# A change to a kernel

A Trainium2 kernel in raw Bass. Each change is traced through the code before it is run; then its result is given, and at the end why.

## The inputs

From the reference program:

~~~python
D_MODEL = 1024
BATCH = 1
SEQ = 256
DEPTH = 1
ATT_HEADS = 8
ATT_KV_HEADS = 2
ATT_HEAD_DIM = 64
ATT_GROUP = ATT_HEADS // ATT_KV_HEADS
WINDOW = 128
ATT_BLOCK = 128
RET_HEADS = 4
RET_KEY_DIM = 128
RET_VAL_DIM = 256
RET_CHUNK = 128
D_FF = -(-8 * D_MODEL // (3 * 256)) * 256
EPS = 1e-6
ATT_Q_W = ATT_HEADS * ATT_HEAD_DIM
ATT_KV_W = ATT_KV_HEADS * ATT_HEAD_DIM
RET_QK_W = RET_HEADS * RET_KEY_DIM
RET_V_W = RET_HEADS * RET_VAL_DIM
IN_WIDTHS = (ATT_Q_W, ATT_KV_W, ATT_KV_W, RET_QK_W, RET_QK_W, RET_V_W, RET_V_W, D_MODEL, D_MODEL)
D_IN = sum(IN_WIDTHS)
CHUNK = 64
MIX_A_WIDTH = D_MODEL // 2
MIX_B_WIDTH = D_MODEL - MIX_A_WIDTH
A_GROUPS = 8
A_GROUP_DIM = MIX_A_WIDTH // A_GROUPS
A_BLOCK = 128
B_HEADS = 8
B_HEAD_DIM = MIX_B_WIDTH // B_HEADS
B_LEFT_CHUNKS = 8
B_BAND = (B_LEFT_CHUNKS + 1) * CHUNK
REL_CLIP = 128
PEER_HEADS = 8
PEER_NKEYS = 128
PEER_EXPERTS = PEER_NKEYS * PEER_NKEYS
PEER_QDIM = 256
PEER_HALF = PEER_QDIM // 2
PEER_TOPK = 16
def setup_inputs(seed=0):
    out = dict(first_inputs(seed))
    for name, value in second_inputs(seed + 1).items():
        if name != "x":
            out[name + "_2"] = value
    return out
def setup_inputs(seed=0):
    import zlib
    import numpy as np
    out = dict(_drawn_inputs(seed))
    spreads = {}
    factors = {'norm_mix': 3.041,
     'att_sinks': 9.862,
     'ret_gn_gain': 6.869,
     'norm_ffn': 3.694,
     'ln_mix_g_2': 3.991,
     'gmlp_norm_g_2': 20.04,
     'q_norm_g_2': 8.0,
     'k_norm_g_2': 8.0,
     'rel_bias_2': 22.477,
     'ln_ffn_g_2': 64.0,
     'gmlp_b_s_2': 3.485}
    for name, (base, spread) in spreads.items():
        noise = np.random.default_rng([zlib.crc32(name.encode()), seed]).standard_normal(out[name].shape)
        drawn = base * np.exp(spread * noise) if base else spread * noise
        out[name] = __import__('jax').numpy.asarray(drawn.astype(out[name].dtype))
    for name, factor in factors.items():
        out[name] = (out[name] * factor).astype(out[name].dtype)
    return out
~~~

## The kernel

This version passes the check below. Parts that the changes do not touch are left out, as marked.

~~~python
import math
from contextlib import ExitStack
import concourse.bass as bass
from concourse import mybir
def two_block_kernel(
    nc, x, x_t, w_in, att_sinks, w_att_o, w_ret_o, w_out, norm_ffn, w_gate, w_up, w_down,
    final_norm, seam_cols, w_in_2, gmlp_norm_g_2, gmlp_ws_t, rel_bias_2,
    w_out_2, ln_ffn_g_2, peer_w_query_2, peer_keys_t, peer_uv, out,
):
    f32, f32r, u32 = mybir.dt.float32, mybir.dt.float32r, mybir.dt.uint32
    ALU, ACT, AX = mybir.AluOpType, mybir.ActivationFunctionType, mybir.AxisListType
    ds = bass.ds
    P = 128
    S, D = x.shape[1], x.shape[2]
    TB = S // P
    KD = D // P
# ... lines 17 to 22 left out
    IN2 = w_in_2.shape[2]
    HALF = D // 2
# ... lines 25 to 27 left out
    CHUNK = 512
# ... lines 29 to 36 left out
    N_FF = FF // 256
    assert N_FF == C_DOWN - C_FF == C_IN2 - C_DOWN
    def numbered(*groups):
        at, first = 0, {}
        for name, count in groups:
            first[name] = at
            at += count
# ... lines 44 to 57 stand in the diff
    HEAD_Q = CHUNK // 2
    M_SECOND = C_OUT2 + 1
    RIGHT_FILLED, LEFT_FILLED = C_OUT2 + 1, C_OUT2 + 2
    FILLED_FIRST, FILLED_SECOND = C_OUT2 + 3, C_OUT2 + 4
    FREED_OUT2 = [(C_OUT2 + 1) // 2 + 1, C_OUT2 // 2 + 1]
    FREED_SECOND = [FREED_OUT2[1] + 2, FREED_OUT2[1] + 1]
    SCORE_JOBS = [(0, 0, 4), (0, 4, 4), (1, 0, 2), (1, 4, 2), (1, 2, 2), (1, 6, 2)]
    PAIRS = HEADS // 2
    FIRST_HEADS, LAST_HEADS = (0, 1, 4, 5), (2, 3, 6, 7)
    PROBS_AT = {(b, h0 + h): 4 * n + h * (b + 1) for n, (b, h0, hn) in enumerate(SCORE_JOBS) for h in range(hn)}
    G_RET, G_BS, G_Q, G_K, G_MIX, G_COLS = 0, 8, 16, 17, 18, 32
# ... lines 69 to 75 left out
    with ctx:
# ... lines 77 to 80 left out
        RAW, BIG, ARENA = 4 * 2048, TB * IN1 + 512, 12288
        AT_RAW = 0
        AT_BIG = AT_RAW + RAW
        AT_ARENA = AT_BIG + BIG
        AT_SPARE = AT_ARENA + ARENA
        AT_LATE = AT_SPARE + 2 * D
# ... lines 87 to 90 left out
        ctx.enter_context(nc.sbuf_tensor("slab", [P, SLAB], f32))
        def at(name, offset, shape, dt=f32):
            return nc.alloc_sbuf_tensor_at(name, shape, dt, offset=slab_at + 4 * offset)
        x_sb = sb("x_sb", [P, TB, D])
        hT = [sb("hT_hi", [P, KD, S], f32r), sb("hT_lo", [P, KD, S], f32r)]
        gains_xT = sb("gains_xT", [P, G_COLS + TB * D])
        gains = gains_xT[:, 0:G_COLS]
# ... lines 98 to 105 stand in the diff
        uv_at = [AT_BIG, AT_W + 4096, AT_W + 6144, AT_BIG + 6144, AT_ARENA + 8192, AT_SPARE, AT_BIG + 10240, AT_ARENA + 2048]
        uv_ring = [at(f"uv_ring{i}", uv_at[i], [P, 2 * D]) for i in range(RING)]
        proj = at("proj", AT_BIG, [P, TB, IN1])
        proj2 = at("proj2", AT_BIG, [P, TB, IN2])
        ffn_row = at("ffn_row", AT_BIG + 2048, [P, D])
        rel_toep = at("rel_toep", AT_BIG + TB * IN2, [P, HEADS, 256])
        final_row = at("final_row", AT_BIG + 7168, [P, D])
        peer_row = at("peer_row", AT_BIG + 10240, [P, D])
        gate_row = at("gate_row", AT_BIG + 11264, [P, HALF])
        junk = at("junk", AT_ARENA, [P, 8, CHUNK])
        probs_of = [at("probs0", AT_ARENA, [P, HEADS, P])[:], at("probs1", AT_ARENA + 1024, [P, HEADS, 2 * P])[:]]
        probs_t = at("probs_t", AT_ARENA + 3072, [P, 24, P])
        qT = at("qT", AT_ARENA + 6144, [P, PAIRS, S])
        kT = at("kT", AT_ARENA + 8192, [P, S])
        ret_qk = at("ret_qk", AT_ARENA + 8704, [P, RH, 2, S])
        attT = [at("attT_hi", AT_ARENA + 10752, [P, 4, S], f32r), at("attT_lo", AT_ARENA, [P, 4, S], f32r)]
        ret_s = xn[:, 0, :].rearrange("p (h c i) -> p h c i", h=RH, c=TB)
        state = xn[:, 1, :].rearrange("p (h v) -> p h v", h=RH)
        ffT = [at("ffT_hi", AT_ARENA, [P, 22, S], f32r), at("ffT_lo", AT_ARENA + 22 * S, [P, 22, S], f32r)]
        ff_rows = xn[:, 0, :].rearrange("p (a b n) -> p a b n", a=2, b=TB)
        ff_silu = xn[:, 1, :].rearrange("p (a b n) -> p a b n", a=2, b=TB)
        kT2 = at("kT2", AT_ARENA + 8192, [P, PAIRS, S])
        sq = at("sq", AT_ARENA + 10240, [P, 2, TB, HALF])
        qp = at("qp", AT_ARENA, [P, TB, CHUNK])
        qpT = at("qpT", AT_ARENA + 1024, [P, 4, S])
        out2_split = [[at(f"out2_{name}{q}", place, [P, 1024], f32r) for q, place in enumerate(places)] for name, places in (
            ("hi", (AT_BIG + 7168, AT_SPARE, AT_BIG + 5120, AT_BIG + 6144)),
            ("lo", (AT_ARENA + 8192, AT_ARENA + 9216, AT_ARENA, AT_SPARE + 1024)))]
        first_split = [[at(f"first_{name}{q}", place, [P, 2, HEAD_Q], f32r) for q, place in enumerate(places)] for name, places in (
            ("hi", (AT_EXTRA, AT_ARENA + 6656, AT_ARENA + 7168, AT_ARENA + 7680)),
            ("lo", (AT_ARENA + 3072, AT_ARENA + 3584, AT_BIG + 11264, AT_BIG + 11776)))]
        keys_t = at("keys_t", AT_ARENA + 10240, [P, HP, P])
        peer_sc = at("peer_sc", AT_ARENA + 4096, [P, TB * PEER_HEADS, 2 * P])
# ... lines 139 to 164 left out
        bn = at("bn", AT_LATE, [P, TB * RH, 6])
        mv = at("mv", AT_LATE + 64, [P, TB * RH, 2])
        T = AT_BIG + 8192
        tk_work = at("tk_work", T, [P, 2 * P])
        tk_rest = at("tk_rest", T + 256, [P, 2 * P])
        cand = at("cand", T + 512, [P, TOPK * TOPK])
        cand_rest = at("cand_rest", T + 768, [P, TOPK * TOPK])
# ... lines 172 to 177 stand in the diff
        tk_ix = at("tk_ix", T + 1344, [P, 2, TOPK], u32)
        tk_ixf = at("tk_ixf", T + 1376, [P, 2, TOPK])
        pos = at("pos", T + 1408, [P, TOPK], u32)
        pos_ij = at("pos_ij", T + 1424, [P, 2, TOPK], u32)
        pos_f = at("pos_f", T + 1456, [P, 2, TOPK])
        picked = at("picked", T + 1488, [P, 2, TOPK])
        eidx_f = at("eidx_f", T + 1520, [P, TOPK])
        ROW = AT_BIG + 5120
        best = [sb("best0", [P, TOPK]), at("best1", ROW, [P, TOPK])]
        g_exp, g_soft, hid, hid_g, wgt = [[at(f"{name}{i}", ROW + TOPK * (1 + 2 * n + i), [P, TOPK]) for i in range(2)]
                                          for n, name in enumerate(("g_exp", "g_soft", "hid", "hid_g", "wgt"))]
        neg_best, g_sum = [[at(f"{name}{i}", ROW + 256 + 16 * n + 8 * i, [P, 1]) for i in range(2)] for n, name in enumerate(("neg_best", "g_sum"))]
# ... lines 190 to 206 left out
        third_landed, fourth_landed = [sem(f"third_landed{q}") for q in range(4)], [sem(f"fourth_landed{q}") for q in range(4)]
# ... lines 208 to 211 left out
        tr_filled = sem("tr_filled")
        tr_out = [sem("tr_out0"), sem("tr_out1")]
        mm_filled = sem("mm_filled")
# ... lines 215 to 224 left out
        gate_v_ready, gated_ready, qk_normed = sem("gate_v_ready"), sem("gated_ready"), sem("qk_normed")
# ... lines 226 to 256 left out
        def first_raw(k):
            return raw[:, 0, k // 4, (k % 4) * CHUNK:(k % 4 + 1) * CHUNK]
        block = ctx.enter_context(nc.Block())
        def landed(c):
            ffn_so_far = len([k for k in range(C_FF, C_DOWN) if k % 2 == c % 2 and k <= c])
            return 16 * (c // 2 + 1) + 16 * ffn_so_far
        def query_raw(n, q, cols):
# ... lines 264 to 270 stand in the diff
                return w_split[0][:, q, i * CHUNK:(i + 1) * CHUNK].rearrange("p (k n) -> p k n", k=2)
            return w_split[0][:, q, :].rearrange("p (k n) -> p k n", k=2) if i else query_hi_at[:, q]
        FIRST_COLS = slice(0, HEAD_Q)
        QUERY_COLS = [slice(HEAD_Q, CHUNK)] + 3 * [slice(0, CHUNK)]
        def score_at(b, head):
            return head if b else head + 2 if head >= 6 else 10 + head
        def job_of(name, n):
            return (n % 2, n // 2) if name in NORM else (n // 2, n % 2)
        SQUARES = numbered(("norm1", 4), ("norm2", 4), ("final", 8), ("gate", 2), ("norm4", 4))
        ALL_SQUARES = SQUARES["norm4"] + 4
        IN2_COLS = [D, D + CHUNK, HALF, 2 * D, 0]
        @block.sync
        def _(sp):
            def load_x(b):
                sp.dma_start(x_sb[:, b, :], x[0, b * P:(b + 1) * P, :]).then_inc(x_landed[b], 16)
            def load_xt(piece, k, n):
                cols = slice(G_COLS + k * S if k else 0, G_COLS + (k + n) * S)
                sp.dma_start(gains_xT[:, cols], x_t[:, cols]).then_inc(xt_landed[piece], 16)
            def load_first(k):
                sp.dma_start(first_raw(k), w_in[0, k * P:(k + 1) * P, 0:CHUNK]).then_inc(first_landed[k], 16)
# ... lines 291 to 297 left out
            def half_free(c, half):
                if not (isinstance(c, int) and c < 2):
                    sp.wait_ge(lo_ready, (c - 2) * 4 + (2 * half + 2))
            def load(c, par, w, at, k_tiles=KD, width=CHUNK, halves=range(2)):
                kh = k_tiles // 2
                for half in halves:
                    half_free(c, half)
                    sp.dma_start(raw[:, par, half, 0:kh * width].rearrange("p (k n) -> p k n", k=kh),
                                 w.rearrange("(k p) n -> p k n", p=P)[:, half * kh:(half + 1) * kh, ds(at, width)]).then_inc(w_landed[par][half], 16)
            def load_ff(c, par, at):
                for half in range(2):
                    half_free(c, half)
                    dst = raw[:, par, half, :].rearrange("p (k n) -> p k n", k=KD // 2)
                    for off, w in ((0, w_gate[0]), (256, w_up[0])):
                        sp.dma_start(dst[:, :, off:off + 256], w.rearrange("(k p) n -> p k n", p=P)[:, half * 4:half * 4 + 4, ds(at, 256)]
                                     ).then_inc(w_landed[par][half], 16)
            def load_down(c, par, kk):
                for half in range(2):
                    half_free(c, half)
                    sp.dma_start(raw[:, par, half, 0:D].unsqueeze(1),
# ... lines 318 to 323 left out
            with sp.Fori(0, 5) as i:
# ... lines 325 to 332 left out
            with sp.Fori(0, 5) as i:
# ... lines 334 to 337 left out
            with sp.Fori(0, 5) as i:
# ... lines 339 to 344 left out
            def load_query(n, half):
                sp.dma_start(raw[:, (C_QUERY + n) % 2, half, :].rearrange("p (k n) -> p k n", k=KD // 2),
                             peer_w_query_2[0].rearrange("(k p) n -> p k n", p=P)[:, half * 4:half * 4 + 4, n * CHUNK:(n + 1) * CHUNK]
                             ).then_inc(w_landed[(C_QUERY + n) % 2][half], 16)
            def load_quarter(n, q, quarter_landed):
                sp.dma_start(query_raw(n, q, slice(0, CHUNK)),
                             peer_w_query_2[0].rearrange("(k p) n -> p k n", p=P)[:, 2 * q:2 * q + 2, n * CHUNK:(n + 1) * CHUNK]
                             ).then_inc(quarter_landed[q], 16)
            for q in range(4):
                load_quarter(2, q, third_landed)
            for half in range(2):
                sp.wait_ge(out2_lo_ready, 2 * half + 2)
                load_query(0, half)
# ... lines 358 to 367 stand in the diff
            for i, n in enumerate((1, 0)):
                sp.wait_ge(out_ready, i + 2)
                sp.dma_start(out[0, P:2 * P, n * CHUNK:(n + 1) * CHUNK], xn[:, 1, n * CHUNK:(n + 1) * CHUNK]).then_inc(stored, 16)
            sp.wait_ge(stored, 16 * 3)
        @block.gpsimd
        def _(pool):
# ... lines 374 to 396 left out
            pool.wait_ge(tr_filled, TR["merged"] + 4)
# ... lines 398 to 408 left out
            def gather(k, par, width=2 * D):
# ... lines 410 to 414 left out
            for k in range(TOPK):
                pool.wait_ge(row_free, k + 1)
                if k == 0:
                    pool.wait_ge(mm_filled, MM["o_band_1"] + 1)
# ... lines 419 to 440 left out
            for k in range(TOPK):
                pool.wait_ge(row_free, LAST * TOPK + k + 1)
                gather(k, 1, 2 * D if k < APART else D)
            for k in range(APART, TOPK):
                nc.gpsimd.indirect_dma_start(
                    out=uv_ring[k % RING][:, D:2 * D], out_offset=None, in_=peer_uv,
                    element_offset=D, in_offset=bass.IndirectOffsetOnAxis(ap=expert[1][:, k:k + 1], axis=0),
                ).then_inc(v_landed[k - APART], 16)
        @block.scalar
        def _(act):
# ... lines 451 to 455 left out
                    if q < 3:
                        act.wait_ge(w_used, prev * 3 + (q + 1))
                    else:
                        act.wait_ge(g_filled[1], prev + 1)
                    nc.scalar.activation(w_split[0][:, q, 0:n], raw[:, par, q // 2, (q % 2) * n:(q % 2 + 1) * n], ACT.Copy).then_inc(hi_ready, 1)
            def hi_at(c, **kw):
# ... lines 462 to 468 stand in the diff
            def scaled(name, n):
                act.wait_ge(scale_ready, SCALES[name] + n)
            def residual_in(c, b):
                act.wait_ge(g_free[2 * (c % 2) + b], c // 2 + 1)
            def root_of(name, b):
                act.wait_ge(var_ready, RS[name] + b + 1)
# ... lines 475 to 495 left out
            def tr_out_copy(n, dst, rows=P, scale=1.0, tiles=4):
                act.wait_ge(tr_filled, n + 1)
# ... lines 498 to 501 left out
            def hi_columns(name, jobs=range(4), dst=hT[0], gain=None):
                for n in jobs:
                    half, b = job_of(name, n)
                    t = TR[name] + n
                    act.wait_ge(tr_filled, t + 1)
                    if gain is None:
# ... lines 508 to 514 left out
            def values_hi(b):
                m = MM[f"o_band_{b}"]
                act.wait_ge(g_filled[b], C_IN2 + 5)
                act.wait_ge(mm_filled, m + 1)
                nc.scalar.activation(hT[0][:, 4:8, b * P:(b + 1) * P], mmb[m % 2][:].rearrange("p (k t) -> p k t", k=4), ACT.Copy).then_inc(tr_hi, 1)
            def one_hi_columns(name, half, b):
                t = TR[name]
                act.wait_ge(tr_filled, t + 1)
                nc.scalar.activation(hT[0][:, 4 * half:4 * half + 4, b * P:(b + 1) * P], trb[t % 2][:].rearrange("p (k t) -> p k t", k=4),
                                     ACT.Copy).then_inc(tr_hi, 1)
            def norm_behind(name, c):
# ... lines 526 to 529 left out
                squares(0, 1)
# ... lines 531 to 533 left out
                squares(1, 1)
# ... lines 535 to 544 left out
            for b in range(TB):
                act.wait_ge(x_landed[b], 16)
                for half in range(2):
                    squares(b, half)
# ... lines 549 to 616 left out
            for b in range(TB):
                residual_in(C_OUT, b)
                squares(b, 0)
# ... lines 620 to 626 left out
            def ff_hi(f, par):
                p = (TR["ff"] + par) % 2
                act.wait_ge(tr_filled, f + (TR["ff"] + 1))
# ... lines 630 to 659 left out
            def squares_of(b, half, at, ready, count):
                act.wait_ge(ready, count)
                nc.scalar.activation(junk[:, at + 2 * b + half, :], x_sb[:, b, half * CHUNK:(half + 1) * CHUNK], ACT.Square,
                                     scale=D ** -0.5, accum_out=ss[:, at + 2 * b + half:at + 2 * b + half + 1]).then_inc(squared, 1)
# ... lines 664 to 690 left out
            def key_columns(b):
                tr_out_copy(TR["qk_band"] + 2 * b + 1, kT2[:, :, b * P:(b + 1) * P], scale=gains[:, G_K:G_K + 1])
            def qk_squares(n):
                for b in range(TB):
                    act.wait_ge(g_free[2 * n + b], (C_IN2 + n) // 2 + 1)
                    nc.scalar.activation(sq[:, n, b, :], proj2[:, b, IN2_COLS[n]:IN2_COLS[n] + CHUNK], ACT.Square).then_inc(qk_squared, 1)
# ... lines 697 to 707 left out
            for b in range(TB):
                act.wait_ge(g_free[b], (C_IN2 + 2) // 2 + 1)
                nc.scalar.activation(xn[:, b, 0:HALF], proj2[:, b, HALF:D], ACT.Square, accum_out=ss[:, b:b + 1]).then_inc(squared, 1)
# ... lines 711 to 714 left out
            root("gate", TB)
# ... lines 716 to 718 left out
            def probs_columns(jobs):
                for n in jobs:
                    tr_out_copy(P_BAND[n], probs_t[:, 4 * n:4 * n + 4, :])
            def gmlp_u(b):
                tile_out(C_IN2 + 4, 0, b, proj2[:, b, 0:HALF], ACT.Gelu_apprx_tanh, scale=scales[:, SC_IN2 + b:SC_IN2 + b + 1])
# ... lines 724 to 733 left out
            def query_hi(n, quarters):
                for q in quarters:
                    if n < 2:
                        act.wait_ge(w_landed[(C_QUERY + n) % 2][q // 2], landed(C_QUERY + n))
                    else:
                        act.wait_ge((third_landed if n == 2 else fourth_landed)[q], 16)
# ... lines 740 to 746 left out
            out2_hi((0, 1))
            probs_columns((0, 1))
            softmax_exp(2, 1, FIRST_HEADS)
            for n in (4, 5):
                act.wait_ge(mm_out[(MM["s_band"] + n) % 2], (MM["s_band"] + n) // 2 + 1)
            out2_hi((2,))
            values_hi(0)
# ... lines 754 to 780 stand in the diff
                scaled("norm4", 1)
                act.wait_ge(g_filled[0], FILLED_FIRST)
                nc.scalar.activation(first_row[:], gemm[2][:, 0:HEAD_Q], ACT.Copy, scale=query_scale(0)).then_inc(g_free[2], 1)
                t = TR["first_q"]
                act.wait_ge(tr_filled, t + 1)
                nc.scalar.activation(first_t[:], trb[t % 2][:, 0:2 * P].rearrange("p (k t) -> p k t", k=2), ACT.Copy).then_inc(tr_out[t % 2], 1)
            def second_out():
                act.wait_ge(g_filled[0], FILLED_SECOND)
                nc.scalar.activation(qp[:, 0, HEAD_Q:CHUNK], gemm[2][:, HEAD_Q:CHUNK], ACT.Copy, scale=query_scale(0)).then_inc(g_free[2], 1)
            def second_columns():
                t = TR["second_q"]
                act.wait_ge(tr_filled, t + 1)
                nc.scalar.activation(qpT[:, 2:4, 0:P], trb[t % 2][:, 0:2 * P].rearrange("p (k t) -> p k t", k=2), ACT.Copy).then_inc(tr_out[t % 2], 1)
            def second_scores():
                m = MM["second_s"]
# ... lines 796 to 803 left out
            def query_score(n, b):
                return MM["s_0_1"] if n == 0 else MM[f"s_{n}"] + b
            def query_columns(n, b):
                tr_out_copy(query_turn(n, b), qpT[:, :, b * P:(b + 1) * P])
            def scores_out(n, b):
                at = score_at(b, 2 * n)
                mm_out_copy(query_score(n, b), peer_sc[:, at:at + 2, :].rearrange("p n k -> p (n k)"))
            def best_exp(n, par):
# ... lines 812 to 824 stand in the diff
            nc.scalar.preload_act_table(ACT.Exp)
            second_columns()
            best_exp(0, 0)
            nc.scalar.preload_act_table(ACT.Gelu_apprx_tanh)
            second_scores()
            def weigh(n, par, b, exp_next=True, after={}):
# ... lines 831 to 868 left out
        def _(dve):
# ... lines 870 to 879 left out
            def lo_columns(name, jobs=range(4), gain=None):
                for n in jobs:
# ... lines 882 to 884 left out
                    if gain is None:
# ... lines 886 to 894 left out
            def one_lo_columns(name, half, b):
                t = TR[name]
                dve.wait_ge(tr_hi, SPLIT[name] + 1)
                cols = slice(b * P, (b + 1) * P)
                V.tensor_tensor(hT[1][:, 4 * half:4 * half + 4, cols], trb[t % 2][:].rearrange("p (k t) -> p k t", k=4),
                                hT[0][:, 4 * half:4 * half + 4, cols].bitcast(f32), ALU.subtract).then_inc(tr_out[t % 2], 1)
            def copy_out_tr(n, dst, src):
                dve.wait_ge(tr_filled, n + 1)
                V.tensor_copy(dst, src).then_inc(tr_out[n % 2], 1)
            def inverse_root(at, width, job, dst=None, done=None):
# ... lines 905 to 913 left out
                ins = V.tensor_tensor(r if dst is None else dst, r, t, ALU.mult)
                if done is None:
# ... lines 916 to 924 left out
            def gained(b, half, row):
                cols = slice(half * CHUNK, (half + 1) * CHUNK)
                V.tensor_tensor(xn[:, b, cols], x_sb[:, b, cols], row[:, cols], ALU.mult).then_inc(normed, 1)
# ... lines 928 to 1086 left out
            def residual(c, n, tiles=range(TB), scale=None, ready=None):
                p = c % 2
                for b in tiles:
                    dve.wait_ge(g_filled[b], c + 1 if ready is None else ready)
                    xs = x_sb[:, b, n * CHUNK:(n + 1) * CHUNK]
                    if scale is None:
# ... lines 1093 to 1158 left out
            def down_in(b, halves=range(2)):
                dve.wait_ge(g_filled[b], C_IN2)
                for n in halves:
                    xs = x_sb[:, b, n * CHUNK:(n + 1) * CHUNK]
                    V.tensor_tensor(xs, gemm[2 * n + b][:], xs, ALU.add).then_inc(g_free[2 * n + b], len([c for c in range(C_DOWN, C_IN2) if c % 2 == n]))
            def times_gain(b):
                dve.wait_ge(tr_filled, TR["norm3"] + 2 * b + 2)
                dve.wait_ge(squared, SQUARES["final"] + 2 * (b + 1))
                for n in range(2):
                    cols = slice(n * CHUNK, (n + 1) * CHUNK)
                    V.tensor_tensor(x_sb[:, b, cols], x_sb[:, b, cols], final_row[:, cols], ALU.mult).then_inc(final_ready, 1)
# ... lines 1170 to 1202 left out
            for b in range(TB):
                qk = proj2[:, b, D:2 * D].rearrange("p (n h d) -> p n h d", n=2, d=HD)
                each = rstd[:, 0:32].rearrange("p (n b h) -> p n b h", n=2, b=TB)[:, :, b, :]
                V.tensor_tensor(qk, qk, each.unsqueeze(3).to_broadcast([P, 2, HEADS, HD]), ALU.mult).then_inc(qk_normed, 1)
            def query_band(b):
                t = TR["qk_band"] + 2 * b
                dve.wait_ge(tr_filled, t + 1)
                V.tensor_scalar(qT[:, :, b * P:(b + 1) * P], trb[t % 2][:].rearrange("p (i t) -> p i t", i=PAIRS),
                                gains[:, G_Q:G_Q + 1], HD_SCALE, ALU.mult, ALU.mult).then_inc(tr_out[t % 2], 1)
            def band_scores(jobs):
                for n in jobs:
                    b, h0, hn = SCORE_JOBS[n]
                    m, w = MM["s_band"] + n, (b + 1) * P
# ... lines 1216 to 1224 left out
            def band_max(b, jobs_out):
                for p in range(2):
                    dve.wait_ge(mm_out[p], (MM["s_band"] + jobs_out) // 2)
# ... lines 1228 to 1233 left out
            dve.wait_ge(squared, SQUARES["gate"] + 2)
# ... lines 1235 to 1241 left out
            def band_probs(b, part=0, parts=1):
                n = HEADS // parts
                dve.wait_ge(exp_done, TB * HEADS + 1 + b * HEADS + n * (part + 1))
                def heads(t):
                    return t if parts == 1 else t.rearrange("p (g a h) w -> p a g h w", g=2, a=2)[:, part]
                sums = den[:, b, :].unsqueeze(2)
                me.link(V.reciprocal(heads(sums), heads(sums)))
                V.tensor_tensor(heads(probs_of[b]), heads(probs_of[b]), heads(sums.to_broadcast([P, HEADS, (b + 1) * P])), ALU.mult).then_inc(probs_ready, 1)
            def values_lo(b):
                m = MM[f"o_band_{b}"]
                dve.wait_ge(tr_hi, SPLIT[f"values_{b}"] + 1)
                cols = slice(b * P, (b + 1) * P)
                V.tensor_tensor(hT[1][:, 4:8, cols], mmb[m % 2][:].rearrange("p (k t) -> p k t", k=4), hT[0][:, 4:8, cols].bitcast(f32),
                                ALU.subtract).then_inc(mm_out[m % 2], 1)
            def gate_out(n):
                m = MM["gate"] + n
                dve.wait_ge(mm_filled, MM["gate"] + 2)
# ... lines 1259 to 1266 left out
            def gated(b):
                for n in range(2):
                    dve.wait_ge(mm_out[(MM["gate"] + n) % 2], (MM["gate"] + n) // 2 + 1)
                dve.wait_ge(g_free[b], (C_IN2 + 4) // 2 + 1)
                V.tensor_tensor(proj2[:, b, 0:HALF], proj2[:, b, 0:HALF], proj2[:, b, HALF:D], ALU.mult).then_inc(gated_ready, 1)
            def out2_lo(quarters):
                for q in quarters:
                    dve.wait_ge(out2_hi_ready, q + 1)
                    V.tensor_tensor(out2_split[1][q][:], raw[:, 1, q // 2, (q % 2) * 1024:(q % 2 + 1) * 1024],
                                    out2_split[0][q][:].bitcast(f32), ALU.subtract).then_inc(out2_lo_ready, 1)
# ... lines 1277 to 1283 left out
            def out2_row(b, half):
                c = C_OUT2 + half
                residual(c, half, (b,), scale=SC_FINAL, ready=None if b == 0 else RIGHT_FILLED if half else LEFT_FILLED)
                dve.wait_ge(g_free[2 * (c % 2) + b], c // 2 + 1)
                gained(b, half, peer_row)
# ... lines 1289 to 1296 left out
                V.tensor_tensor(query_main(1, n, q), query_raw(n, q, QUERY_COLS[n]), query_main(0, n, q).bitcast(f32), ALU.subtract).then_inc(lo_ready, 1)
            band_probs(0)
            band_scores((4, 5))
            in2_lo(4, quarters=(2,))
            band_max(1, 6)
            in2_lo(4, quarters=(3,))
            inverse_root(0, TB, RS["gate"])
# ... lines 1304 to 1333 stand in the diff
                dve.sem_inc(dve_held, 1)
            def selection(n, par, scores=()):
                halves = [slice(a * P, (a + 1) * P) for a in range(2)]
                hits = [hit[:], cand_rest[:].rearrange("p (i j) -> p i j", i=TOPK)]
                def tops(eight, values):
                    settled()
# ... lines 1340 to 1404 left out
            first_scores = mmb[MM["first_s"] % 2][:, 0:2 * P]
            def both_halves(eight):
                values = tk_rest[:] if eight else first_scores
                halves = [slice(a * P, (a + 1) * P) for a in range(2)]
                cols = slice(8 * eight, 8 * eight + 8)
                me.settle()
                dve.sem_inc(dve_held, 1)
                for a in range(2):
                    me.put(V.max(tk_top[:, a, cols], values[:, halves[a]]))
                me.settle()
                dve.sem_inc(dve_held, 1)
                for a in range(2):
                    me.put(V.max_index(tk_ix[:, a, cols], tk_top[:, a, cols], values[:, halves[a]]))
# ... lines 1418 to 1422 left out
            def first_eight():
                me.settle()
                me.put(V.tensor_copy(tk_ixf[:, :, 0:EIGHT], tk_ix[:, :, 0:EIGHT]))
                me.put(sums(corner, EIGHT))
                me.settle()
                dve.sem_inc(dve_held, 1)
                me.put(V.max(best[0][:, 0:EIGHT], corner))
# ... lines 1430 to 1435 stand in the diff
            def without_first_eight():
                dve.sem_inc(dve_held, 1)
                me.put(V.match_replace(corner_rest, best[0][:, 0:EIGHT], corner, -3.0e38))
                me.put(V.match_replace(tk_rest[:, 0:P], tk_top[:, 0, 0:EIGHT], first_scores[:, 0:P], -3.0e38))
                me.settle()
                V.match_replace(tk_rest[:, P:2 * P], tk_top[:, 1, 0:EIGHT], first_scores[:, P:2 * P], -3.0e38).then_inc(mm_out[MM["first_s"] % 2], 1)
                dve.wait_ge(mm_out[MM["first_s"] % 2], MM["first_s"] // 2 + 1)
# ... lines 1443 to 1456 left out
            def dots(n, par, b, rows):
                for k in rows:
                    dve.wait_ge(row_landed[k % RING], n * 32 + 16 * (k // RING + 1))
                    u_row = uv_ring[k % RING][:, 0:D]
# ... lines 1461 to 1478 left out
            def first_tile_out():
                dve.wait_ge(row_free, RING + ROWS)
                for n in range(2):
                    cols = slice(n * CHUNK, (n + 1) * CHUNK)
                    ins = V.tensor_tensor(xn[:, 0, cols], gemm[n][:], x_sb[:, 0, cols], ALU.add)
# ... lines 1484 to 1486 left out
            def last_tile_out():
                right = x_sb[:, 1, CHUNK:D]
                def weighed(k):
                    dve.wait_ge(wgt_done, (TB * PEER_HEADS - 1) * TOPK + k + 1)
                    dve.wait_ge(v_landed[k - APART], 16)
                    return dict(in0=uv_ring[k % RING][:, D + CHUNK:2 * D], scalar=wgt[1][:, k:k + 1], in1=right, op0=ALU.mult, op1=ALU.add)
# ... lines 1493 to 1495 left out
                V.scalar_tensor_tensor(out=xn[:, 1, CHUNK:D], **weighed(APART + 1)).then_inc(out_ready, 1)
                dve.wait_ge(half_added, 1)
                V.tensor_tensor(xn[:, 1, 0:CHUNK], gemm[2][:], x_sb[:, 1, 0:CHUNK], ALU.add).then_inc(out_ready, 1)
            def scored(m):
                return [(m % 2, m // 2 + 1)]
            dve.wait_ge(mm_filled, MM["first_s"] + 1)
            both_halves(0)
            first_eight()
            out2_row(1, 1)
            for q in range(4):
                query_lo(0, q)
            one_lo_columns("norm4_11", 1, 1)
            without_first_eight()
            out2_row(1, 0)
            whole_grid()
            variance("norm4", 1)
            one_lo_columns("norm4_01", 0, 1)
# ... lines 1513 to 1516 left out
            late_scores = {0: scored(MM["second_s"]), 1: scored(MM["s_1"]), 3: scored(MM["s_2"]), 5: scored(MM["s_3"]), 7: scored(MM["s_3"] + 1)}
# ... lines 1518 to 1533 left out
        def _(pe):
# ... lines 1535 to 1546 left out
            def turn(n, sources, rows=P):
                bank = tr_bank(n)
                for i, src in enumerate(sources):
                    last = nc.tensor.transpose(bank[0:rows, i * P:i * P + src.shape[0]], src, ident[0:src.shape[0], 0:src.shape[0]])
                last.then_inc(tr_filled, 1)
            def three(bank, act_k, w, b, first, last):
                cols = slice(b * P, (b + 1) * P)
                nc.tensor.matmul(bank, act_k[0][:, cols], w[0], start=first, stop=False)
                nc.tensor.matmul(bank, act_k[0][:, cols], w[1], start=False, stop=False)
                return nc.tensor.matmul(bank, act_k[1][:, cols], w[0], start=False, stop=last)
# ... lines 1557 to 1561 left out
            def product(c, par, free_at, lhs=hT, k_tiles=KD, width=CHUNK, before={}, ready=None, by_tile=False):
                per = k_tiles // 4
                for q, b in [(q, b) for b in range(TB) for q in range(4)] if by_tile else [(q, b) for q in range(4) for b in range(TB)]:
# ... lines 1565 to 1568 left out
                    if ready is not None:
# ... lines 1570 to 1594 left out
            def seam_columns(b, halves=range(2)):
                def rows(n, half, b):
                    pe.wait_ge(g_free[2 * half + b], (C_IN2 - 2 + half) // 2 + 1)
                    return x_sb[:, b, half * CHUNK:(half + 1) * CHUNK]
# ... lines 1599 to 1722 left out
            def ff_rows_turned(i, par):
# ... lines 1724 to 1731 left out
                last.then_inc(tr_filled, 1)
# ... lines 1733 to 1759 left out
            for b in range(TB):
                for f, q in [(f, q) for f in (9, 10) for q in range(4)] if b == 0 else [(f, q) for q in range(4) for f in (9, 10)]:
# ... lines 1762 to 1766 left out
                    cols = slice((f - 9) * CHUNK, (f - 8) * CHUNK)
                    last = three(gemm[2 * n + b][:], [a[:, 2 * f + k, :] for a in ffT], [w[:, q, cols] for w in w_split], b, False, f == 10 and k == 1)
# ... lines 1769 to 1777 left out
            def turn_band(b, is_k):
                if not is_k:
                    pe.wait_ge(qk_normed, b + 1)
                at = D + HALF * is_k
                turn(TR["qk_band"] + 2 * b + is_k, [proj2[:, b, at + i * P:at + (i + 1) * P] for i in range(PAIRS)])
            def score_band(jobs):
                for n in ((0, 1) if jobs[0] == 0 else (2, 3) if jobs[0] == 2 else ()):
                    tr_ready(TR["qk_band"] + n)
                scores("s_band", lambda rows, i: kT2[rows, i, :], jobs)
            product_at(C_IN2 + 3, before={(0, 0): lambda: turn_band(0, 0), (0, 1): lambda: turn_band(0, 1), (1, 0): lambda: turn_band(1, 0),
                                          (1, 1): lambda: turn_band(1, 1), (2, 0): lambda: score_band((0, 1)), (3, 0): lambda: score_band((2, 3))})
            def turn_band_probs(jobs):
                for n in jobs:
                    b, h0, hn = SCORE_JOBS[n]
                    pe.wait_ge(probs_ready, TB + (1, 1, 2, 2, 3, 3)[n])
                    turn(P_BAND[n], [probs_of[b][:, h0 + h, kb * P:(kb + 1) * P] for h in range(hn) for kb in range(b + 1)])
            def band_values(b, pairs=range(PAIRS)):
                if 0 in pairs:
                    for n in ((0, 1), (2, 3, 4, 5))[b]:
                        tr_ready(P_BAND[n])
                    for t in range(b + 1):
                        pe.wait_ge(g_free[2 + t], (C_IN2 + 3) // 2 + 1)
                bank = mm_bank(MM[f"o_band_{b}"])
                for i in pairs:
                    for kb in range(b + 1):
                        for g in range(2):
                            h = 2 * i + g
                            last = nc.tensor.matmul(bank[g * HD:(g + 1) * HD, i * P:(i + 1) * P], proj2[:, kb, 2 * D + h * HD:2 * D + (h + 1) * HD],
                                                    probs_t[:, PROBS_AT[b, h] + kb, :], start=(kb == 0), stop=(kb == b))
                if PAIRS - 1 in pairs:
                    last.then_inc(mm_filled, 1)
            def gate():
                pe.wait_ge(gate_v_ready, TB)
                pe.wait_ge(ws_masked, 1)
                for n in range(2):
                    bank = mm_bank(MM["gate"] + n)
                    for g in range(4):
                        at = HALF + (4 * n + g) * HD
                        last = nc.tensor.matmul(bank[:, g * P:(g + 1) * P], ws_t[:, 4 * n + g, :], proj2[:, :, at:at + HD], start=True, stop=True)
                    last.then_inc(mm_filled, 1)
            def mixed_columns(b):
                pe.wait_ge(gated_ready, b + 1)
                turn(TR[f"mixed_0{b}"], [proj2[:, b, i * P:(i + 1) * P] for i in range(4)])
            def mixed_ready(q, b):
                if q == 0:
                    tr_ready(TR[f"mixed_0{b}"])
                if q == 2:
                    mm_ready(MM[f"o_band_{b}"])
            def norm4_columns(half, b):
                pe.wait_ge(normed, 4 * (NORM["norm4"] - 1) + 2 * b + (half if b == 0 else 1 - half) + 1)
# ... lines 1828 to 1835 stand in the diff
                return last
            def out2_a(q, b, first=0, final=3):
                pe.wait_ge(out2_lo_ready, q + 1)
                if q == first:
                    pe.wait_ge(g_free[2 + b], (C_IN2 + 3) // 2 + 1)
                mixed_ready(q, b)
                last = steps(gemm[2 + b][:], lambda i, q, j: out2_split[i][q][:, j * CHUNK:(j + 1) * CHUNK], q, b, first=first, final=final)
# ... lines 1843 to 1846 left out
            def out2_b(q, b, ks=(0, 1)):
                pe.wait_ge(lo_ready, 4 * C_OUT2 + q + 1)
                if q == 0:
                    pe.wait_ge(g_free[b], (C_IN2 + 4) // 2 + 1)
                mixed_ready(q, b)
                last = steps(gemm[b][:], lambda i, q, j: w_split[i][:, q, j * CHUNK:(j + 1) * CHUNK], q, b, ks)
                if 1 in ks:
                    done(q, b, last)
# ... lines 1855 to 1871 left out
            def turn_query(n, b):
                pe.wait_ge(g_free[2 + b], FREED_SECOND[b] + n)
                turn(TR["q_0_1"] if n == 0 else TR[f"q_{n}"] + b, [qp[:, b, i * P:(i + 1) * P] for i in range(4)])
            def score_query(n, b):
                tr_ready(TR["q_0_1"] if n == 0 else TR[f"q_{n}"] + b)
                bank = mm_bank(MM["s_0_1"] if n == 0 else MM[f"s_{n}"] + b)
# ... lines 1878 to 1883 stand in the diff
            for q in range(4):
# ... lines 1885 to 1905 stand in the diff
                    norm4_columns(1, 1)
                out2_a(q, 1, 2, 1)
            for q in range(4):
                if q == 3:
                    norm4_columns(0, 1)
                second_part(q, 0)
# ... lines 1912 to 1918 left out
            bank = mm_bank(MM["second_s"])
# ... lines 1920 to 1922 left out
            def add_rows(b, i, begin=False, end=False, after={}, first=0, rows=TOPK, at=0):
                for k in range(first, first + rows):
# ... lines 1925 to 1928 left out
                    for n in range(1 if last_head and k >= APART else 2):
                        last_row = (APART - 1 if n else TOPK - 1) if last_head else TOPK - 1
                        last = nc.tensor.matmul(gemm[2 * b + n][:], diag[k % 4][:], uv_ring[k % RING][:, D + n * CHUNK:D + (n + 1) * CHUNK],
# ... lines 1932 to 1965 left out
def kernel(**inputs):
# ... lines 1967 to 1972 left out
    laid["seam_cols"] = np.concatenate([np.asarray(inputs[name]).reshape(8, 128).T for name in ("ln_mix_g_2", "final_norm")], axis=1)
    laid["gmlp_ws_t"] = np.asarray(inputs["gmlp_w_s_2"])[0].transpose(2, 0, 1)
    head_gains = [np.tile(np.asarray(inputs[name]), (1, 2)) for name in ("q_norm_g_2", "k_norm_g_2")]
    gain_cols = np.concatenate([np.asarray(inputs["ret_gn_gain"]).reshape(8, 128), np.asarray(inputs["gmlp_b_s_2"])[0], *head_gains,
                                np.asarray(inputs["norm_mix"]).reshape(8, 128)], axis=0).T
# ... lines 1978 to 1989 left out
~~~

## The check

Each version is built for the chip and then run in the instruction-level simulator with its race detector on. The run must end, and the outputs must be finite and agree with the reference within bounds. A version can fail by a data race, a semaphore race, a deadlock, NaN or inf, wrong values, a read of memory that it has not written, or a refusal by the build. The simulator fills memory that was never written with NaN and refuses most reads of bytes that still belong to an earlier tile.

## Change 1, to the kernel above

~~~diff
--- before.py
+++ after.py
@@ -44,14 +44,14 @@
         return first
     TR = numbered(("q_att", 2), ("k_att", 1), ("ret_qk", 4), ("p_att", 6),
                   ("ret", 4), ("merged", 4), ("norm2", 4), ("ff", 11), ("norm3", 4),
-                  ("qk_band", 4), ("p_0", 2), ("p_1a", 2), ("p_1b", 2), ("mixed_00", 1), ("mixed_01", 1), ("norm4_00", 1),
+                  ("qk_band", 4), ("p_0", 2), ("mixed_00", 1), ("mixed_01", 1), ("norm4_00", 1), ("p_1a", 2), ("p_1b", 2),
                   ("norm4_10", 1), ("first_q", 1), ("norm4_11", 1), ("norm4_01", 1), ("second_q", 1),
                   ("q_0_1", 1), ("q_1", 2), ("q_2", 2), ("q_3", 2))
     P_BAND = [TR["p_0"], TR["p_0"] + 1, TR["p_1a"], TR["p_1a"] + 1, TR["p_1b"], TR["p_1b"] + 1]
     SPLIT = numbered(("att", 2), ("ret", 4), ("merged", 4), ("norm2", 4), ("ff", 11), ("norm3", 4), ("values_0", 1), ("mixed_00", 1), ("mixed_01", 1), ("norm4_00", 1),
                      ("norm4_10", 1), ("values_1", 1), ("norm4_11", 1), ("norm4_01", 1))
     MM = numbered(("s_att", 6), ("ret_s", 4), ("o_att", 2), ("ret_state", 2), ("ret_o", 4),
-                  ("s_band", 6), ("o_band_0", 1), ("gate", 2), ("o_band_1", 1), ("first_s", 1), ("second_s", 1), ("s_0_1", 1),
+                  ("s_band", 6), ("o_band_0", 1), ("gate", 2), ("first_s", 1), ("o_band_1", 1), ("second_s", 1), ("s_0_1", 1),
                   ("s_1", 2), ("s_2", 2), ("s_3", 2))
     RS = numbered(("norm1", 1), ("ret", 1), ("norm2", 2), ("final", 2), ("band", 1), ("gate", 1), ("norm4", 2))
     NORM = numbered(("norm2", 1), ("norm3", 1), ("norm4", 1))
@@ -98,8 +98,8 @@
         xn = gains_xT[:, G_COLS:G_COLS + TB * D].rearrange("p (b d) -> p b d", b=TB)
         w_both = at("w_both", AT_W, [P, 2, 4, 1024], f32r)
         w_split = [w_both[:, i] for i in range(2)]
-        last_at = (AT_BIG + 2048, AT_BIG + 3072, AT_BIG + 4096, AT_ARENA + 5632)
-        last_raw = [at(f"last_raw{q}", place, [P, 2, CHUNK]) for q, place in enumerate(last_at)]
+        last_at = ((AT_BIG + 2560, CHUNK), (AT_BIG + 3584, CHUNK), (AT_BIG + 2048, IN2), (AT_ARENA + 5632, CHUNK))
+        last_raw = [at(f"last_raw{q}", place, [P, 2, apart]) for q, (place, apart) in enumerate(last_at)]
         raw = at("raw", AT_RAW, [P, 2, 2, 2048])
         query_hi_at = at("query_hi", AT_RAW + 4096, [P, 4, 2, CHUNK], f32r)
         late_raw = at("late_raw", AT_LATE, [P, 4, 2, CHUNK])
@@ -172,6 +172,7 @@
         hit = at("hit", T + 1024, [P, TOPK, TOPK])
         expert = [at(f"expert{i}", T + 1280 + TOPK * i, [P, TOPK], u32) for i in range(2)]
         diag = [at(f"diag{i}", T + 1536 + 128 * i, [P, P]) for i in range(4)]
+        norm_junk = at("norm_junk", T, [P, CHUNK])
         first_row = at("first_row", T + 1536, [P, 2 * P])
         first_t = at("first_t", T + 1792, [P, 2, P])
         tk_top = at("tk_top", T + 1312, [P, 2, TOPK])
@@ -264,7 +265,7 @@
             if n == 2:
                 return late_raw[:, q]
             if n == 3:
-                return last_raw[q][:]
+                return last_raw[q][:, :, 0:CHUNK]
             return raw[:, (C_QUERY + n) % 2, q // 2, (q % 2) * 1024:(q % 2 + 1) * 1024].rearrange("p (k n) -> p k n", k=2)[:, :, cols]
         def query_main(i, n, q):
             if n == 0:
@@ -358,10 +359,11 @@
             for half in range(2):
                 sp.wait_ge(lo_ready, 4 * C_OUT2 + 2 * half + 2)
                 load_query(1, half)
-            sp.wait_ge(gated_ready, TB)
-            load_quarter(3, 1, fourth_landed)
+            sp.wait_ge(tr_filled, TR["mixed_01"] + 1)
+            for q in (0, 1):
+                load_quarter(3, q, fourth_landed)
             sp.wait_ge(mm_filled, MM["o_band_1"] + 1)
-            for q in (0, 2, 3):
+            for q in (2, 3):
                 load_quarter(3, q, fourth_landed)
             sp.wait_ge(out_ready, 1)
             sp.dma_start(out[0, 0:P, :], xn[:, 0, :]).then_inc(stored, 16)
@@ -462,7 +464,7 @@
                 hi(c - 1, c % 2, landed(c), **kw)
             def squares(b, half, spill=None):
                 cols = slice(half * CHUNK, (half + 1) * CHUNK)
-                nc.scalar.activation(junk[:, 4 + 2 * b + half if spill is None else spill, :], x_sb[:, b, cols], ACT.Square, scale=D ** -0.5,
+                nc.scalar.activation(junk[:, 4 + 2 * b + half, :] if spill is None else spill, x_sb[:, b, cols], ACT.Square, scale=D ** -0.5,
                                      accum_out=ss[:, 2 * b + half:2 * b + half + 1]).then_inc(squared, 1)
             def scale_of(at):
                 return lambda b: scales[:, at + b:at + b + 1]
@@ -754,27 +756,25 @@
             softmax_exp(2, 1, LAST_HEADS)
             nc.scalar.preload_act_table(ACT.Gelu_apprx_tanh)
             gmlp_u(0)
-            probs_columns((2, 3))
             out2_hi((3,))
-            probs_columns((4, 5))
             out2_main_hi(0)
             out2_main_hi(1)
+            gmlp_u(1)
             one_hi_columns("mixed_00", 0, 0)
             out2_main_hi(2)
-            gmlp_u(1)
             nc.scalar.preload_act_table(ACT.Sqrt)
             out2_main_hi(3)
             first_hi((0, 1))
             one_hi_columns("mixed_01", 0, 1)
             residual_in(C_OUT2, 0)
-            squares(0, 0)
+            squares(0, 0, norm_junk[:])
             one_hi_columns("norm4_00", 0, 0)
             first_hi((2, 3))
+            probs_columns((2, 3, 4, 5))
             residual_in(C_OUT2 + 1, 0)
-            squares(0, 1)
+            squares(0, 1, norm_junk[:])
             one_hi_columns("norm4_10", 1, 0)
             root_of("norm4", 0)
-            values_hi(1)
             def query_scale(b):
                 return scales[:, SC_PEER + b:SC_PEER + b + 1]
             def first_query():
@@ -812,13 +812,14 @@
                 act.wait_ge(best_ready, n + 1)
                 nc.scalar.activation(g_exp[par][:], best[par][:], ACT.Exp, bias=neg_best[par][:], accum_out=g_sum[par][:]).then_inc(gexp_done, 1)
             first_query()
+            values_hi(1)
             query_hi(0, range(4))
             residual_in(C_OUT2 + 1, 1)
             act.wait_ge(squared, SQUARES["norm4"] + 2)
-            squares(1, 1, 5)
+            squares(1, 1, junk[:, 5, :])
             one_hi_columns("norm4_11", 1, 1)
             residual_in(C_OUT2, 1)
-            squares(1, 0, 4)
+            squares(1, 0, junk[:, 4, :])
             one_hi_columns("norm4_01", 0, 1)
             root_of("norm4", 1)
             second_out()
@@ -1304,30 +1305,30 @@
             for b in range(TB):
                 V.scalar_tensor_tensor(out=proj2[:, b, HALF:D], in0=proj2[:, b, HALF:D], scalar=rstd[:, b:b + 1], in1=gate_row[:],
                                        op0=ALU.mult, op1=ALU.mult).then_inc(gate_v_ready, 1)
-            band_probs(1, 0, 2)
             values_lo(0)
             out2_lo((0,))
-            band_probs(1, 1, 2)
             gate_out(0)
             gate_out(1)
+            out2_lo((1,))
             gated(0)
-            out2_lo((1, 2, 3))
+            out2_lo((2, 3))
+            gated(1)
             one_lo_columns("mixed_00", 0, 0)
             out2_main_lo(0)
+            band_probs(1, 0, 2)
             out2_main_lo(1)
-            gated(1)
+            out2_row(0, 0)
             out2_main_lo(2)
             out2_main_lo(3)
+            one_lo_columns("mixed_01", 0, 1)
+            band_probs(1, 1, 2)
+            one_lo_columns("norm4_00", 0, 0)
+            out2_row(0, 1)
             first_lo((0, 1))
-            out2_row(0, 0)
-            one_lo_columns("mixed_01", 0, 1)
-            one_lo_columns("norm4_00", 0, 0)
             first_lo((2, 3))
-            out2_row(0, 1)
             variance("norm4", 0)
             one_lo_columns("norm4_10", 1, 0)
             peer_scale(0)
-            values_lo(1)
             dve.sem_inc(row_free, RING)
             def settled():
                 me.settle()
@@ -1430,6 +1431,7 @@
                 me.put(V.scalar_tensor_tensor(out=eidx_f[:, 0:1], in0=tk_ixf[:, 0, 0:1], scalar=float(NKEYS), in1=tk_ixf[:, 1, 0:1], op0=ALU.mult, op1=ALU.add))
                 me.settle()
                 V.tensor_copy(expert[0][:, 0:1], eidx_f[:, 0:1]).then_inc(expert_ready, 1)
+                values_lo(1)
                 dve.sem_inc(dve_held, 1)
                 me.link(V.max_index(pos[:, 0:EIGHT], best[0][:, 0:EIGHT], corner))
                 experts_of(0, 1, EIGHT, side=EIGHT)
@@ -1828,8 +1830,7 @@
                 turn(TR[f"norm4_{half}{b}"], [xn[:, b, half * CHUNK + i * P:half * CHUNK + (i + 1) * P] for i in range(4)])
             product_at(C_IN2 + 4, by_tile=True, before={
                 (0, 0): lambda: score_band((4, 5)), (1, 0): lambda: turn_band_probs((0, 1)), (3, 0): lambda: band_values(0),
-                (0, 1): lambda: (turn_band_probs((2, 3)), gate()), (2, 1): lambda: turn_band_probs((4, 5)),
-                (3, 1): lambda: mixed_columns(0)})
+                (0, 1): gate})
             def steps(bank, w, q, b, ks=(0, 1), first=0, final=3):
                 for j in ks:
                     last = three(bank, [a[:, 2 * q + j, :] for a in hT], [w(i, q, j) for i in range(2)], b, q == first and j == 0, q == final and j == 1)
@@ -1878,6 +1879,7 @@
                 for i in range(4):
                     last = nc.tensor.matmul(bank[:, i * P:(i + 1) * P], qpT[:, i, b * P:(b + 1) * P], keys_t[:, 4 * n + i, :], start=True, stop=True)
                 last.then_inc(mm_filled, 1)
+            mixed_columns(0)
             for q in (2, 3, 0, 1):
                 out2_a(q, 0, 2, 1)
             mixed_columns(1)
@@ -1885,21 +1887,22 @@
                 if q == 2:
                     norm4_columns(0, 0)
                 out2_b(q, 0)
-            band_values(1)
+            turn_band_probs((2, 3, 4, 5))
             norm4_columns(1, 0)
             for q in range(4):
                 first_part(q, 0)
-            out2_b(0, 1, (0,))
+            band_values(1, (0,))
             pe.wait_ge(g_free[2], FREED_OUT2[1] + 1)
             turn(TR["first_q"], [first_row[:, i * P:(i + 1) * P] for i in range(2)])
-            out2_b(0, 1, (1,))
+            band_values(1, (1,))
             tr_ready(TR["first_q"])
             pe.wait_ge(keys_landed, 16)
             bank = mm_bank(MM["first_s"])
             for i in range(2):
                 last = nc.tensor.matmul(bank[:, i * P:(i + 1) * P], first_t[:, i, :], keys_t[:, i, :], start=True, stop=True)
             last.then_inc(mm_filled, 1)
-            for q in range(1, 4):
+            band_values(1, (2, 3))
+            for q in range(4):
                 out2_b(q, 1)
             for q in (2, 3, 0, 1):
                 if q == 0:
~~~

### Trace

1. Hunks in order.
   - TR: `norm4_00`, `mixed_00` and `mixed_01` now come before `p_1a`/`p_1b`. MM: `first_s` now comes before `o_band_1`.
   - `last_at`: new places, and quarter 2 is spread with pitch IN2. `query_raw` slices `0:CHUNK`.
   - `norm_junk` is added at T.
   - SP: quarters 0 and 1 of query 3 wait on `tr_filled`; quarters 2 and 3 wait on `o_band_1`.
   - `squares` takes an AP as its spill.
   - ACT: `probs_columns(2..5)`, `gmlp_u(1)` and `values_hi(1)` move.
   - DVE: `gated`, `band_probs(1)`, `out2_row(0,0)` and `values_lo(1)` move.
   - PE: second-tile probability turns and `band_values(1)` move, the latter split by pairs.

2. TR numbers. Summing the groups gives qk_band 40–43, p_0 44–45, mixed_00 46, mixed_01 47, norm4_00 48, p_1a 49–50, p_1b 51–52, norm4_10 53, first_q 54. PE issue order: `turn_band_probs((0, 1))` 44, 45; `mixed_columns(0)` 46; `mixed_columns(1)` 47; `norm4_columns(0, 0)` at q == 2, 48; `turn_band_probs((2, 3, 4, 5))` 49–52; then 53 and 54. This matches, so each `tr_filled` wait of the form n + 1 names the right turn. The body of `tr_bank` is left out; parity alternation by n holds in the new order.

3. Releases of the transpose banks. Bank 0: 46 by DVE, 48 by DVE, 50 and 52 by ACT. Bank 1: 47 by DVE, 49 and 51 by ACT, 53 by DVE. Increments come from two engines, but each release needs its own fill (`tr_filled` directly, or `tr_hi` behind it), and the bank is refilled only once its predecessor is out.

4. MM numbers. o_band_0 is 24, gate 25–26, first_s 27, o_band_1 28, second_s 29. PE starts `band_values(1, (0,))` in bank 0 before `first_s` in bank 1, yet `mm_filled` is raised by first_s first, because o_band_1's increment sits behind `if PAIRS - 1 in pairs`. So 28 means first_s and 29 means o_band_1. Bank 0 was last released by `gate_out(1)` (26) and bank 1 by `gate_out(0)` (25). DVE's `mm_out[MM["first_s"] % 2]` wait is index 1 at 27 // 2 + 1 = 14, met by its own match_replace. `values_lo(1)` releases index 0. Consistent.

5. Does splitting the pairs break accumulation? For each i, kb 0 starts and kb 1 adds before the next i begins. The g halves write partitions 0–63 and 64–127, which are different quadrants. The Trainium skill's PSUM page says a starting matmul clears bits, not data, over the bank on the quadrants it writes. Pair 0 is complete before pair 1 starts, and first_s uses the other bank.

6. Deadlock, traced around the loop.
   - DVE `values_lo(0)` needs ACT `values_hi(0)`, which is earlier on ACT. PE `gate` then frees `gate_out`.
   - DVE `gated(0)` needs `gmlp_u(0)`; `out2_lo((2, 3))` needs `out2_hi((3,))`; `gated(1)` needs `gmlp_u(1)`. On ACT all three precede `one_hi_columns("mixed_00", 0, 0)`.
   - PE's `out2_a` on tile 0 needs `out2_lo` and mixed_00's low part, both done before DVE blocks in `out2_row(0, 0)`.
   - `out2_b(0, 0)` and `out2_b(1, 0)` need `out2_main_lo(0)` and `(1)`; turn 48 needs that row's `normed`. `out2_b(2, 0)` needs `out2_main_lo(2)`, which follows the row on DVE. There is no cycle.

7. The next stretch. Turns 49–52 need `probs_ready` at TB+2 and TB+3, the low parts of mixed_01 and norm4_00, and ACT `probs_columns`. DVE issues both `band_probs` parts before waiting for norm4_00's high part. ACT reaches `probs_columns` after `residual_in(C_OUT2, 0)`, fed by `out2_row(0, 0)`. DVE `out2_row(0, 1)` needs `out2_b(3, 0)`, which precedes turn 49. Closed.

8. `values_lo(1)` now sits inside `first_eight`. It waits for `values_hi(1)`, which follows `first_query` and waits for `mm_filled` 29. PE finishes `band_values(1, (2, 3))` directly after first_s, with no wait on DVE's selection. PE's `mixed_ready(2, 1)` then gets `mm_out[0]`, and only afterwards does DVE enter `out2_row(1, 1)`. SPLIT keeps values_1 after norm4_10, and ACT issues them in that order.

9. Query-3 buffers. With IN2 = 2560, proj2 tile 1 has u at 2560, v at 3072, q/k at 3584 and values at 4608–5120. Quarter 0 covers 2560–3584 and quarter 1 covers 3584–4608. The mixed_01 turn reads u after `gated(1)`, and PE ran `gate` and the q/k turns before it, so `tr_filled` at 48 covers their reads. Quarter 2 lands on 2048–2560 and 4608–5120, exactly both value blocks; quarter 3 lands on ARENA+5632–6656, in probs_t and qT. Both wait for o_band_1, the last reader of values and probs_t. The slice `0:CHUNK` gives the old [P, 2, 512] shape, with partitions in dim 0.

10. Probabilities now live longer. probs1 is ARENA+1024–3072, and the old junk rows 4 and 5 (2048–3072) would strike it; hence `norm_junk` at BIG+8192–8704. Rows 5 and 4 are reused by `squares(1, 1, ...)` and `squares(1, 0, ...)` only after ACT has waited for turns 49–52. `first_lo((0, 1))` writes ARENA+3072–4096, probs_t blocks 0–7, tile 0 only; second-tile blocks begin at 4096. peer_sc starts at 4096 and is written only after second_s.

11. Are the two squares into `norm_junk` ordered? Between them ACT issues the norm4_00 copy, DVE waits for its `tr_hi`, then `out2_row(0, 1)` raises the g_free that `residual_in(C_OUT2 + 1, 0)` awaits. ScalarE is strict FIFO according to the Trainium skill's TensorE page, so the chain covers the first write. The later users tk_work and tk_rest come after DVE's `variance("norm4", 0)`, whose body is left out; the norm4_10 copy after the second square gives the same chain. Other tensors at T may be allocated in omitted lines.

12. `row_free` is now raised before `values_lo(1)`. The first gather still waits `mm_filled` at `MM["o_band_1"] + 1` = 29, so uv_ring[0] over proj2 is safe, and the pool queue holds later gathers behind it. Their further guards are left out; out2_b and `out2_a` of tile 1 followed o_band_1 before as well.

13. Weighing: no fault appears in the printed lines. The riskiest new access is quarters 0 and 1 landing in proj2 tile 1, closed by `sp.wait_ge(tr_filled, TR["mixed_01"] + 1)`. Second is the reused `norm_junk`, closed by the g_free chain. The version is expected to pass.

Verdict before the run: it passes the check (chance of passing: 84 in 100).

### Result

The version passed the check. It also gave the right result on a Trainium2 chip.

## Why change 1 passed

A near version failed with a data race:

~~~text
RaceCondition: Single-core race (core 0)
WRITE(last_raw2_52) without proper synchronization with prior op READ(proj2_66) which is PE instruction #2254, but this WRITE is only synchronized with PE instructions through #2253. The current op is SDMA packets on HWDGE queue of SP (qSPDynamicHW) engines 0,1,2,3,4,5,6,7,8,9,10,11,12,13,14,15 (#137 on engine 0).
Prior Instruction I-7802 :  PE Matmult wait:S[mm_out1]>=13 out=[dt.float32@mmb1_set+256:[[512, 64], [1, 128]]] in=[dt.float32@probs_t_75_set+1536:[[3072, 128], [1, 128]], dt.float32@proj2_66_set+2304:[[5120, 128], [1, 64]]] start_tensor_calc=True stop_tensor_calc=False tile_size=(128, 64) tile_position=(0, 0) 
[cut]
~~~

From that version to this one (the hunks that bear on the fault; 4 others are left out):

~~~diff
--- before.py
+++ after.py
@@ -52,5 +52,5 @@
                      ("norm4_10", 1), ("values_1", 1), ("norm4_11", 1), ("norm4_01", 1))
     MM = numbered(("s_att", 6), ("ret_s", 4), ("o_att", 2), ("ret_state", 2), ("ret_o", 4),
-                  ("s_band", 6), ("o_band_0", 1), ("gate", 2), ("o_band_1", 1), ("first_s", 1), ("second_s", 1), ("s_0_1", 1),
+                  ("s_band", 6), ("o_band_0", 1), ("gate", 2), ("first_s", 1), ("o_band_1", 1), ("second_s", 1), ("s_0_1", 1),
                   ("s_1", 2), ("s_2", 2), ("s_3", 2))
     RS = numbered(("norm1", 1), ("ret", 1), ("norm2", 2), ("final", 2), ("band", 1), ("gate", 1), ("norm4", 2))
~~~

The change splits second-tile `band_values` around the `first_s` product. `band_values(1, (0,))` and `(1,)` run first, then `first_s` raises `mm_filled`, then `band_values(1, (2, 3))` runs, and only its `if PAIRS - 1 in pairs` branch raises it for o_band_1. A wait on `MM["o_band_1"] + 1` is a count, so the number must follow the order of increments. `("first_s", 1), ("o_band_1", 1)` gives 27 and 28: SP waits for 29, raised after the last value matmul. This rule comes from the code.

The near version numbered o_band_1 27 and first_s 28. SP then waited for 28, which `first_s` supplied. The message fits: `last_raw2` is ordered through PE #2253, likely the last `first_s` matmul, while #2254 still reads proj2 at 2304 = 2048 + 4·64, head 4, pair 2, writing column 256 of bank 1. Those are tile 0's values, which quarter 2 overwrites.

The `norm_junk` lines close another hazard that the message does not name. `squares(0, 0)` in row 4 would overwrite heads 4 and 5 of probs1 before turn 50. The norm4_00 chain orders that turn after the write, so it would read squares.

The trace in hindsight. The forecast was right. Step 4 decided it: 28 means first_s, 29 means o_band_1, and the increments come in that order. Step 9 then placed quarters 2 and 3 behind 29.

Step 10 is partly false: "the old junk rows 4 and 5 (2048–3072) would strike it". Only row 4 would. `squares(0, 1)`, the row 5 write, is issued after `probs_columns((2, 3, 4, 5))`, whose `tr_filled` waits cover all four second-tile turns.

Steps 3, 11 and 12 rested partly on left-out lines: `tr_bank`, `variance` and the later gather guards. The pass in the simulator and the right result on the chip settle those doubts for this version.

To carry over. When a change splits a product so that another raises the shared fill counter before it, check that the numbering follows the order of the increments, and recount every wait on either name, a DMA's reuse of the source included.
